# A change to a kernel

A Trainium2 kernel in Tile for eight cores. Each change is traced through the code before it is run; then its result is given, and at the end why.

## The inputs

From the reference program:

~~~python
D_MODEL = 2048
BATCH = 1
SEQ = 256
DEPTH = 1
HEAD_DIM = 128
MIX_WIDTH = D_MODEL
GDN_WIDTH = MIX_WIDTH // 2
MOBA_WIDTH = MIX_WIDTH - GDN_WIDTH
GDN_HEADS = GDN_WIDTH // HEAD_DIM
MOBA_HEADS = MOBA_WIDTH // HEAD_DIM
CONV_WIDTH = 4
GDN_CHUNK = 64
MOBA_BLOCK = 256
MOBA_TOPK = 3
MOBA_QCHUNK = 16
MEM_LEN = 256
MEM_HEADS = 4
MEM_WIDTH = MEM_HEADS * HEAD_DIM
D_FF = 4 * D_MODEL
NORM_EPS = 1e-6
IN_SPLITS = (GDN_WIDTH, GDN_WIDTH, GDN_WIDTH, GDN_WIDTH, GDN_HEADS, GDN_HEADS,
             MOBA_WIDTH, MOBA_WIDTH, MOBA_WIDTH)
IN_WIDTH = sum(IN_SPLITS)
kernel_name = 'hybrid_gdn_moba_block'
F32 = jnp.float32
_drawn_inputs = setup_float32
def setup_float32(seed: int = 0) -> dict:
    key = jax.random.key(0)
    ks = jax.random.split(key, 24)
    nrm = lambda kk, shape, fan_in: jax.random.normal(kk, shape, F32) * fan_in ** -0.5
    gain = lambda kk, n: 1.0 + 0.02 * jax.random.normal(kk, (DEPTH, n), F32)
    dt = jnp.exp(jax.random.uniform(ks[5], (DEPTH, GDN_HEADS), F32, np.log(1e-3), np.log(1e-1)))
    return {
        'x': jax.random.normal(ks[0], (BATCH, SEQ, D_MODEL), F32),
        'mem': jax.random.normal(ks[1], (BATCH, MEM_LEN, D_MODEL), F32),
        'pre_mix_norm': gain(ks[2], D_MODEL),
        'w_in': nrm(ks[3], (DEPTH, D_MODEL, IN_WIDTH), D_MODEL),
        'conv_w': nrm(ks[4], (DEPTH, CONV_WIDTH, 3 * GDN_WIDTH), CONV_WIDTH),
        'a_log': jnp.log(jax.random.uniform(ks[6], (DEPTH, GDN_HEADS), F32, 1.0, 16.0)),
        'dt_bias': dt + jnp.log(-jnp.expm1(-dt)),
        'gdn_norm_w': gain(ks[7], HEAD_DIM),
        'w_out': nrm(ks[8], (DEPTH, MIX_WIDTH, D_MODEL), MIX_WIDTH),
        'post_mix_norm': gain(ks[9], D_MODEL),
        'pre_mem_norm': gain(ks[10], D_MODEL),
        'mem_kv_norm': gain(ks[11], D_MODEL),
        'w_mq': nrm(ks[12], (DEPTH, D_MODEL, MEM_WIDTH), D_MODEL),
        'w_mk': nrm(ks[13], (DEPTH, D_MODEL, MEM_WIDTH), D_MODEL),
        'w_mv': nrm(ks[14], (DEPTH, D_MODEL, MEM_WIDTH), D_MODEL),
        'w_mo': nrm(ks[15], (DEPTH, MEM_WIDTH, D_MODEL), MEM_WIDTH),
        'post_mem_norm': gain(ks[16], D_MODEL),
        'pre_mlp_norm': gain(ks[17], D_MODEL),
        'w_up': nrm(ks[18], (DEPTH, D_MODEL, D_FF), D_MODEL),
        'w_down': nrm(ks[19], (DEPTH, D_FF, D_MODEL), D_FF),
        'post_mlp_norm': gain(ks[20], D_MODEL),
    }
def setup_float32(seed=0):
    import zlib
    import numpy as np
    out = dict(_drawn_inputs(seed))
    spreads = {}
    factors = {'gdn_norm_w': 4.431,
     'post_mix_norm': 3.825,
     'pre_mem_norm': 4.91,
     'mem_kv_norm': 3.389,
     'post_mem_norm': 45.393,
     'pre_mlp_norm': 51.857,
     'post_mlp_norm': 86.044}
    for name, (base, spread) in spreads.items():
        noise = np.random.default_rng([zlib.crc32(name.encode()), seed]).standard_normal(out[name].shape)
        drawn = base * np.exp(spread * noise) if base else spread * noise
        out[name] = __import__('jax').numpy.asarray(drawn.astype(out[name].dtype))
    for name, factor in factors.items():
        out[name] = (out[name] * factor).astype(out[name].dtype)
    return out
def setup_inputs():
    return {k: jnp.asarray(v).astype(jnp.bfloat16) for k, v in setup_float32(0).items()}
~~~

## The kernel

This version passes the check below. Parts that the changes do not touch are left out, as marked.

~~~python
import ml_dtypes
import numpy as np
import concourse.bass as bass
from concourse import mybir
F32 = mybir.dt.float32
BF = mybir.dt.bfloat16
HF = mybir.dt.float16
ACT = mybir.ActivationFunctionType
ALU = mybir.AluOpType
AX = mybir.AxisListType
S8 = ("core_a", "core_b", "hbm")
EPS = 1e-6
NEG = -1e30
D = 2048
T = 256
def input_shard_spec():
    return {
        "mem": (None, "hbm", None),
        "w_mk": (None, None, ("core_a", "core_b")),
        "w_mv": (None, None, ("core_a", "core_b")),
        "w_up": (None, None, S8),
        "w_down": (None, S8, None),
    }
class Bank:
    def __init__(self, make):
        self.make, self.tile, self.left, self.free_at, self.prev = make, None, 0, None, None
    def __getitem__(self, k):
        if self.tile is None:
            self.tile = self.make()
        return self.tile[k]
class Sched:
    LAT = {"P": 0.2, "A": 0.15, "V": 0.15, "G": 0.15, "X": 0.0}
    def __init__(self, t0):
        self.ops, self.wr, self.t0 = [], {}, t0
    def op(self, eng, dur, fn, r=(), w=(), ps=(), need=1, at=0.0):
        o = dict(i=len(self.ops), eng=eng, dur=dur, fn=fn, deps=[], ps=list(ps), need=need, at=at, succ=[])
        for t in r:
            assert t in self.wr, t
            for d in self.wr[t]:
                if d not in o["deps"]:
                    o["deps"].append(d)
        for t in w:
            self.wr.setdefault(t, []).append(o["i"])
        for b in o["ps"]:
            b.left += 1
            if eng == "P":
                if b.prev is not None and b.prev not in o["deps"]:
                    o["deps"].append(b.prev)
                b.prev = o["i"]
        for d in o["deps"]:
            self.ops[d]["succ"].append(o["i"])
        self.ops.append(o)
        return o
    def arrive(self, tok, at):
        self.op("X", 0.0, None, w=[tok], at=at)
    def run(self):
        ops = self.ops
        for o in reversed(ops):
            o["cp"] = o["dur"] + max([ops[x]["cp"] + self.LAT[o["eng"]] for x in o["succ"]], default=0.0)
        nd = [len(o["deps"]) for o in ops]
        ready = [o["i"] for o in ops if nd[o["i"]] == 0]
        free = {}
        banks = 8
        rel = []
        while ready:
            best = {}
            starts = {}
            for i in ready:
                o = ops[i]
                t = max(free.get(o["eng"], self.t0), o["at"]) if o["eng"] != "X" else o["at"]
                for d in o["deps"]:
                    p = ops[d]
                    lat = self.LAT[p["eng"]]
                    if p["eng"] == "P" and o["eng"] == "P":
                        lat = 0.0
                    t = max(t, p["end"] + lat)
                new = [b for b in o["ps"] if b.free_at is None and not getattr(b, "live", False)]
                if new:
                    live = sorted(rel)
                    tb = t
                    k = 0
                    avail = banks - sum(1 for x in live if x > tb)
                    while avail < o["need"] and k < len(live):
                        if live[k] > tb and live[k] != float("inf"):
                            tb = live[k]
                        avail = banks - sum(1 for x in live if x > tb)
                        k += 1
                    if avail < o["need"]:
                        continue
                    t = tb
                starts[i] = t
            assert starts, "no op can take a PSUM bank"
            tmin = min(starts.values())
            first = min((i for i in starts if starts[i] <= tmin + 1e-9), key=lambda i: -ops[i]["cp"])
            eng = ops[first]["eng"]
            i = max((i for i in starts if ops[i]["eng"] == eng and starts[i] <= tmin + 0.03), key=lambda i: ops[i]["cp"])
            o = ops[i]
            o["start"] = starts[i]
            o["end"] = o["start"] + o["dur"]
            if eng != "X":
                free[eng] = o["end"] if eng != "V" and eng != "A" else o["end"] + 0.01
            for b in o["ps"]:
                if not getattr(b, "live", False):
                    b.live = True
                    b.slot = len(rel)
                    rel.append(float("inf"))
                b.left -= 1
                b.last = max(getattr(b, "last", 0.0), o["end"])
                if b.left == 0:
                    rel[b.slot] = b.last + 0.2
            if o["fn"] is not None:
                o["fn"]()
            ready.remove(i)
            for x in o["succ"]:
                nd[x] -= 1
                if nd[x] == 0:
                    ready.append(x)
        assert all("end" in o for o in ops)
def _consts():
    i = np.arange(128)
# ... lines 121 to 126 left out
    def neg(mask):
        return np.where(mask, 0.0, NEG).astype(np.float32)
# ... lines 129 to 138 left out
def _pack(d, dt):
    off, parts, n = {}, [], 0
    for k, v in d.items():
        off[k] = (n, v.shape[1])
        parts.append(v)
        n += v.shape[1]
    return off, np.ascontiguousarray(np.concatenate(parts, axis=1).astype(dt)), n
def kernel(tc, ins, outs):
    nc = tc.nc
    PE, DVE, SC, PL, SP = nc.tensor, nc.vector, nc.scalar, nc.gpsimd, nc.sync
    ET = mybir.EngineType
# ... lines 150 to 153 left out
    foff, farr, fn = _pack(ffd, np.float32)
# ... lines 155 to 163 left out
        nc.allow_non_contiguous_dma(reason="small loads"),
    ):
        def ps(shape=(128, 512), dt=F32):
            return psp.tile(list(shape), dt, tag="ps", name="pst")
        def sb(shape, dt, name, **kw):
            return pool.tile(list(shape), dt, name=name, tag=kw.pop("tag", name), **kw)
        SC.preload_act_table_set("natural_log_exp_and_others")
        epst = sb([128, 1], F32, "epst")
        PL.memset(epst[:], EPS)
        def rsq(dst, src, scale=1.0):
            SC.activation(dst, src, ACT.Ln, bias=epst[:, 0:1], scale=scale)
            SC.activation(dst, dst, ACT.Exp, scale=-0.5)
        def sigm(dst, src, nscale):
            SC.activation(dst, src, ACT.Exp, scale=nscale)
            SC.activation(dst, dst, ACT.Ln, bias=1.0)
            SC.activation(dst, dst, ACT.Exp, scale=-1.0)
        pid = SP.partition_id()
        pida = SC.partition_id()
        wup = sb([128, 16, 1024], BF, "wup")
        wupf = wup[:].rearrange("p k c -> p (k c)").bitcast(F32)
        ntemp = [0]
        def tf(n=256):
            ntemp[0] += n
            assert ntemp[0] <= 6656
            return wupf[:, 8192 - ntemp[0]:8192 - ntemp[0] + n]
        def tfh(*shape):
            n = int(np.prod(shape))
            t = tf(n // 2).bitcast(HF)
            return t.rearrange("p (a b) -> p a b", b=shape[-1]) if len(shape) > 1 else t
        paced = []
        def wload(out, in_, depth=3):
            i = SP.dma_start(out=out, in_=in_)
            if len(paced) >= depth:
                tc.add_manual_dep(i.ins, paced[-depth].ins.name, mybir.DependencyInfo(
                    mybir.DependencyClass.Sync, mybir.DependencyReason.DATA), reason="pace")
            paced.append(i)
            return i
        x_sb = sb([128, 2, D], BF, "x_sb", tag="xm")
        xv = ins["x"][0].rearrange("(j p) d -> p j d", p=128)
        wrow = sb([16, 128], BF, "wrow")
        crow = sb([12, 128], BF, "crow")
        cbh = sb([128, bn + hn], BF, "cbh")
# ... lines 206 to 209 left out
        hdr = sb([128, 9], F32, "hdr")
        wi = ins["w_in"][0].rearrange("(k p) c -> p k c", p=128)
        win = sb([128, 7, 16, 128], BF, "win", tag="big1")
        order = [("k", 1024), ("v", 2048), ("q", 0), ("mk", 5136), ("mq", 4112), ("z", 3072), ("mv", 6160)]
        W = {nm: win[:, gi] for gi, (nm, off) in enumerate(order)}
        offs = dict(order)
        def load_w(nm):
            SP.dma_start(out=W[nm], in_=wi[:, :, bass.ds(pid * 128 + offs[nm], 128)])
        SC.dma_start(out=wrow[:], in_=ins["pre_mix_norm"][0].rearrange("(k p) -> k p", p=128))
        SC.dma_start(out=crow[:], in_=ins["conv_w"][0].rearrange("t (g c) -> g t c", g=3)[:, :, bass.ds(pida * 128, 128)])
        for qd in range(4):
            SP.dma_start(out=x_sb[:, :, 512 * qd:512 * (qd + 1)], in_=xv[:, :, 512 * qd:512 * (qd + 1)])
        SP.dma_start(out=w16[:], in_=wi[:, :, 4096:4112])
        load_w("k")
        SC.dma_start(out=hdr[:], in_=hd_d[bass.ds(pida, 1), :].broadcast_to([128, 9]))
        SC.dma_start(out=hsc[:, 0:1], in_=ins["a_log"][0:1, bass.ds(pida, 1)].broadcast_to([128, 1]))
        SC.dma_start(out=hsc[:, 1:2], in_=ins["dt_bias"][0:1, bass.ds(pida, 1)].broadcast_to([128, 1]))
        SP.dma_start(out=cbh[:], in_=cb_d[:])
        load_w("v")
        load_w("q")
        load_w("mk")
        gnw = sb([128, 1], BF, "gnw")
        SP.dma_start(out=gnw[:], in_=ins["gdn_norm_w"][0].rearrange("(p o) -> p o", o=1))
        load_w("mq")
        load_w("z")
        wout = sb([128, 2, D], BF, "wout")
        wload(wout[:, 0], ins["w_out"][0][bass.ds(pid * 128, 128), :])
        load_w("mv")
        wload(wout[:, 1], ins["w_out"][0][bass.ds(pid * 128 + 1024, 128), :])
        cf = sb([128, fn], F32, "cf")
        SP.dma_start(out=cf[:], in_=cf_d[:])
        xo = sb([128, 512], BF, "xo")
        nw = {}
        xr = ins["x"][0].rearrange("(h t) d -> h t d", h=2)
        def load_norm(nm):
            t = sb([128, 512], BF, nm)
            SP.dma_start(out=t[:], in_=ins[nm][0:1, :].rearrange("o (c f) -> c o f", f=512).broadcast_to([4, 32, 512]))
            nw[nm] = t
        memw = sb([128, 2, D], BF, "memw", tag="xm")
        mem_sb = memw[:, 0]
        wload(mem_sb, ins["mem"][0])
        kvw = sb([128, 16], BF, "kvw")
        SP.dma_start(out=kvw[:], in_=ins["mem_kv_norm"][0].rearrange("(p k) -> p k", k=16))
        wmk = memw[:, 1].rearrange("p (k c) -> p k c", c=128)
        wload(wmk, ins["w_mk"][0].rearrange("(p k) c -> p k c", k=16))
        wmv = sb([128, 16, 128], BF, "wmv")
        wload(wmv[:], ins["w_mv"][0].rearrange("(p k) c -> p k c", k=16))
        for ch in range(4):
            SP.dma_start(out=xo[32 * ch:32 * ch + 32, :], in_=xr[:, bass.ds(pid * 16, 16), 512 * ch:512 * ch + 512])
        load_norm("post_mix_norm")
        load_norm("pre_mem_norm")
        wmem = sb([128, 2, 4 * D], BF, "wmem")
        wmq = wmem[:, 0].rearrange("p (k c) -> p k c", c=512)
        for i in range(4):
            wload(wmq[:, 4 * i:4 * i + 4], ins["w_mq"][0].rearrange("(k p) c -> p k c", p=128)[:, 4 * i:4 * i + 4])
        wmo = wmem[:, 1].rearrange("p (k c) -> p k c", c=D)
        for i in range(4):
            wload(wmo[:, i], ins["w_mo"][0][128 * i:128 * i + 128, :])
        load_norm("post_mem_norm")
        load_norm("pre_mlp_norm")
        def load_up():
            for i in (0, 2, 4, 6, 1, 3, 5, 7):
                wload(wup[:, 2 * i:2 * i + 2], ins["w_up"][0].rearrange("(k p) c -> p k c", p=128)[:, 2 * i:2 * i + 2])
        def load_dn(a, b):
            for i in range(a, b):
                wload(wdn[i], ins["w_down"][0][128 * i:128 * i + 128, :])
        wdnt = sb([128, 8, D], BF, "wdnt", tag="big1")
        wdn = [wdnt[:, i] for i in range(8)]
        load_norm("post_mlp_norm")
        def CB(nm):
            o, n = boff[nm]
            return cb[:, o:o + n]
        def CF(nm):
            o, n = foff[nm]
            return cf[:, o:o + n]
        def CH(nm):
            o, n = hoff[nm]
            return chf[:, o:o + n]
        kv_all = sb([128, 8, 256], HF, "kv_all")
        r1 = sb([128, 2, D], HF, "r1")
        h3_all = sb([128, 2, 8, 256], BF, "h3_all")
        r2 = r1[:].bitcast(BF)
        o_all = h3_all
        cc_ctx = tc.collective(
            replica_groups=[list(range(8))],
            shared_outs=[kv_all[:], r1[:], h3_all[:]],
            sems=sem_n,
        )
        cc = cc_ctx.__enter__()
        sems = list(cc.sems)
        idt = sb([128, 128], BF, "ident")
        PL.memset(idt[:], 0.0)
        PL.affine_select(out=idt[:], in_=idt[:], pattern=[[-1, 128]], compare_op=ALU.not_equal, fill=1.0, base=0, channel_multiplier=1)
        ident = idt[:]
# ... lines 304 to 311 left out
        PL.affine_select(out=trif[:], in_=onef[:], pattern=[[1, 128]], compare_op=ALU.is_ge, fill=0.0, base=0, channel_multiplier=-1)
# ... lines 313 to 321 left out
        S = Sched(9.5)
        op = S.op
        def bank(shape=(128, 512), dt=F32):
            return Bank(lambda: ps(shape, dt))
        def dP(n, f32=False):
            return max(0.03, n * 0.00052) * (4 if f32 else 1)
        def dV(n):
            return 0.07 + n / 960.0
        def dA(n):
            return 0.07 + n / 1150.0
        def mm(o, l, rh, n, rd, wt, pb, start=True, stop=True, f32=False, need=1, tp=None):
            kw = {} if tp is None else {"tile_position": tp}
            op("P", dP(n, f32), lambda: PE.matmul(o(), l(), rh(), start=start, stop=stop, **kw), r=rd, w=[wt], ps=[pb], need=need)
        def act(dst, src, func, n, rd, wt, pb=(), **kw):
            op("A", dA(n), lambda: SC.activation(dst(), src(), func, **kw), r=rd, w=[wt], ps=pb)
        def rsq_op(dst, src, n, rd, wt, pb=(), scale=1.0):
            op("A", dA(n), lambda: SC.activation(dst, src(), ACT.Ln, bias=epst[:, 0:1], scale=scale), r=rd, w=[wt + "_ln"], ps=pb)
            op("A", dA(n), lambda: SC.activation(dst, dst, ACT.Exp, scale=-0.5), r=[wt + "_ln"], w=[wt])
        def sigm_op(dst, src, nscale, n, rd, wt, pb=()):
            op("A", dA(n), lambda: SC.activation(dst, src(), ACT.Exp, scale=nscale), r=rd, w=[wt + "_e"], ps=pb)
            op("A", dA(n), lambda: SC.activation(dst, dst, ACT.Ln, bias=1.0), r=[wt + "_e"], w=[wt + "_l"])
            op("A", dA(n), lambda: SC.activation(dst, dst, ACT.Exp, scale=-1.0), r=[wt + "_l"], w=[wt])
        def ve(fn, n, rd, wt, pb=()):
            op("V", dV(n), fn, r=rd, w=[wt], ps=pb)
        for tok, at in (("ident", 10.6), ("identf", 11.5), ("wrow", 11.4), ("x0", 11.5), ("x1", 12.3), ("x2", 13.1), ("x3", 13.9), ("crow", 13.5),
                        ("w16", 15.0), ("Wk", 17.9), ("hsc", 17.0), ("hdr", 17.0), ("cbh", 19.0), ("Wv", 21.9), ("Wq", 24.8), ("Wmk", 27.8), ("gnw", 28.0),
                        ("Wmq", 30.7), ("Wz", 33.6), ("wout0", 35.2), ("Wmv", 38.1), ("wout1", 39.7), ("cf", 40.0), ("mem", 41.6), ("kvw", 41.7), ("wmk", 43.2),
                        ("wmv", 44.8), ("xo", 46.5), ("n1", 46.5), ("n2", 46.8), ("wmq", 54.0), ("wmo", 60.0), ("n3", 60.0), ("n4", 60.0)):
            S.arrive(tok, at)
        wcol = sb([128, 28], F32, "wcol")
        b_w, b_c = bank((128, 1024), BF), bank((128, 1024), BF)
        op("P", 0.03, lambda: PE.transpose(b_w[:, 0:16], wrow[:], ident[0:16, 0:16]), r=["wrow", "ident"], w=["pw"], ps=[b_w])
        ve(lambda: DVE.tensor_copy(wcol[:, 0:16], b_w[:, 0:16]), 16, ["pw"], "wcol", [b_w])
        op("P", 0.03, lambda: PE.transpose(b_c[:, 0:12], crow[:], ident[0:12, 0:12]), r=["crow", "ident"], w=["pc_"], ps=[b_c])
        ve(lambda: DVE.tensor_copy(wcol[:, 16:28], b_c[:, 0:12]), 12, ["pc_"], "ccol", [b_c])
        diag = {}
        for gi, nm in ((1, "k"), (2, "v"), (0, "q")):
            diag[nm] = sb([128, 4, 128], HF, "diag_" + nm)
            for tap in range(4):
                op("G", 0.574, lambda nm=nm, gi=gi, tap=tap: PL.tensor_scalar(
                    diag[nm][:, tap], identh, wcol[:, 16 + 4 * gi + tap:17 + 4 * gi + tap], None, ALU.mult), r=["ccol"], w=["diag_" + nm])
        xT = sb([128, 16, T], HF, "xT", tag="send")
# ... lines 364 to 366 left out
        for qd in range(4):
            b = bank((128, 4, T), BF)
            for k4 in range(4):
                for j in range(2):
                    op("P", 0.07, lambda b=b, k4=k4, j=j, kt=4 * qd + k4: PE.transpose(
                        b[:, k4, 128 * j:128 * j + 128], x_sb[:, j, 128 * kt:128 * kt + 128], ident), r=["x%d" % qd, "ident"], w=["pt%d" % qd], ps=[b])
            if qd % 2 == 0:
                op("V", 1.14, lambda b=b, qd=qd: DVE.tensor_tensor(
# ... lines 375 to 385 left out
        XT = ["xT0", "xT1", "xT2", "xT3"]
# ... lines 387 to 394 left out
        def proj(nm):
            b = bank()
            for kt in range(16):
                op("P", dP(256), lambda b=b, kt=kt: PE.matmul(b[:, 0:T], W[nm][:, kt, :], xT[:, kt, :], start=(kt == 0), stop=(kt == 15)),
                   r=["W" + nm, "xT%d" % (kt // 4)], w=["pj_" + nm], ps=[b], need=1 if nm == "k" else 3)
            return b
# ... lines 401 to 431 left out
        R = tf(512).rearrange("p (a b c) -> p a b c", a=2, b=2)
# ... lines 433 to 459 left out
        def raw_op(nm, b):
            ve(lambda: DVE.tensor_tensor(raws[nm][:, 3:3 + T], b[:, 0:T], rbc[:], ALU.mult), 256, ["pj_" + nm, "rbc"], "raw_" + nm, [b])
        def silu_norm(nm, b, dst, scale):
            raw_op(nm, b)
            bc = bank()
# ... lines 465 to 479 left out
        for j in range(2):
# ... lines 481 to 484 left out
            MU = sb([128, 2, 128], HF, "MU%d" % j)
            C = sb([128, 4, 128], HF, "C%d" % j)
# ... lines 487 to 515 left out
        for j in range(2):
            ve(lambda j=j: DVE.tensor_scalar(vb[j][:], sv[:, 128 * j:128 * j + 128], beta[:, j:j + 1], None, ALU.mult), 64, ["sv", "beta"], "vb%d" % j)
        def evac(j, dst, src, n, rd, wt, b, scale=None):
            if j == 0:
                if scale is None:
                    ve(lambda: DVE.tensor_copy(dst, src()), n, rd, wt, [b])
                else:
                    ve(lambda: DVE.tensor_scalar(dst, src(), scale, None, ALU.mult), n, rd, wt, [b])
            else:
                act(lambda: dst, src, ACT.Copy, n, rd, wt, [b], scale=1.0 if scale is None else scale)
        def fl(t):
            return t.rearrange("p a b -> p (a b)")
        TT = []
        for j in range(2):
            MU, X0, C = MUs[j], X0s[j], Cs[j]
            J = str(j)
# ... lines 532 to 553 left out
            for lv in range(4):
                b = bank()
                mm(lambda b=b: b[:, 0:128], lambda C=C, lv=lv: C[:, lv], lambda Dt=Dt: Dt[:, 0], 128, ["C" + J, "D%d" % lv + J], "pY%d" % lv + J, b)
                Y = tfh(128)
# ... lines 558 to 560 left out
                def dstep(b=b, Dt=Dt, Y=Y, n=n, lv=lv):
                    PE.matmul(b[:, 0:128], Dt[:, 1], Y, start=False, stop=(lv == 3))
                    if lv < 3:
                        PE.matmul(b[:, 128:256], Y, Dt[:, 1], start=False, stop=True)
# ... lines 565 to 573 left out
        AT = [sb([128, 128], HF, "AT%d" % j) for j in range(2)]
# ... lines 575 to 589 left out
        PT = sb([128, 3, 128], HF, "PT")
# ... lines 591 to 620 left out
        ve(lambda b=b: DVE.tensor_copy(vn0[:], b[:, 0:128]), 128, ["pu"], "vn0", [b])
        b = bank()
        mm(lambda b=b: b[:, 0:128], lambda: kbg[1][:], lambda: TT[1][:, 0], 128, ["D41", "kbg1"], "pwT", b)
        act(lambda: nwT[:], lambda b=b: b[:, 0:128], ACT.Copy, 128, ["pwT"], "nwT", [b], scale=-1.0)
        b = bank()
        mm(lambda b=b: b[:, 0:128], lambda: ktl[0][:], lambda: vn0[:], 128, ["vn0", "ktl0"], "pS", b)
        ve(lambda b=b: DVE.tensor_copy(S1[:], b[:, 0:128]), 128, ["pS"], "S1", [b])
        b = bank()
        mm(lambda b=b: b[:, 0:128], lambda: TT[1][:, 0], lambda: vb[1][:], 128, ["D41", "vb1"], "pv1a", b, stop=False)
        mm(lambda b=b: b[:, 0:128], lambda: nwT[:], lambda: S1[:], 128, ["pv1a", "nwT", "S1"], "pv1", b, start=False)
        ve(lambda b=b: DVE.tensor_copy(vn1[:], b[:, 0:128]), 128, ["pv1"], "vn1", [b])
        b_o = bank()
        mm(lambda: b_o[:, 0:128], lambda: vn0[:], lambda: AT[0][:], 128, ["vn0", "AT0"], "po0", b_o)
        mm(lambda: b_o[:, 128:256], lambda: S1[:], lambda: qg[:], 128, ["S1", "qg", "po0"], "po1a", b_o, stop=False)
        mm(lambda: b_o[:, 128:256], lambda: vn1[:], lambda: AT[1][:], 128, ["po1a", "vn1", "AT1"], "po", b_o, start=False)
        sqo = sb([128, T], BF, "sq_o")
        act(lambda: sqo[:], lambda: b_o[:, 0:T], ACT.Square, 256, ["po"], "sqo", [b_o], scale=128.0 ** -0.5)
        b = bank()
        mm(lambda b=b: b[:, 0:T], lambda: onesh[:], lambda: sqo[:], 256, ["sqo"], "pno", b)
        rno, on = tf(), tf()
        rsq_op(rno, lambda b=b: b[:, 0:T], 256, ["pno"], "rno", [b])
        ve(lambda: DVE.tensor_tensor(on, b_o[:, 0:T], zr, ALU.mult), 256, ["po", "zg"], "on", [b_o])
        yT = sb([128, 2, T], HF, "yT", tag="junk2")
        ve(lambda: DVE.tensor_tensor(yT[:, 0], on, rno, ALU.mult), 256, ["on", "rno", "ssr"], "yT0")
        mv = sb([128, 2, 128], HF, "mv")
        for j in range(2):
            b = bank()
            for kt in range(16):
                mm(lambda b=b: b[:, 0:128], lambda j=j, kt=kt: xT[:, kt, 128 * j:128 * j + 128], lambda kt=kt: W["mv"][:, kt, :], 128, ["Wmv"] + XT, "pmv%d" % j, b,
                   start=(kt == 0), stop=(kt == 15), need=2)
            if j == 0:
                act(lambda: mv[:, 0], lambda b=b: b[:, 0:128], ACT.Copy, 128, ["pmv0", "rstd"], "mv0", [b], scale=rstd[:, 0:1])
            else:
                ve(lambda b=b: DVE.tensor_scalar(mv[:, 1], b[:, 0:128], rstd[:, 1:2], None, ALU.mult), 128, ["pmv1", "rstd"], "mv1", [b])
        b = bank()
        mm(lambda b=b: b[:, 0:128], lambda: mv[:, 0], lambda: PT[:, 0], 128, ["mv0", "PT0"], "pmo0", b)
        act(lambda: yT[:, 1, 0:128], lambda b=b: b[:, 0:128], ACT.Copy, 128, ["pmo0", "ssr"], "yT10", [b])
        b = bank()
        mm(lambda b=b: b[:, 0:128], lambda: mv[:, 0], lambda: PT[:, 1], 128, ["mv0", "PT1"], "pmo1a", b, stop=False)
        mm(lambda b=b: b[:, 0:128], lambda: mv[:, 1], lambda: PT[:, 2], 128, ["mv1", "pmo1a"], "pmo1", b, start=False)
        ve(lambda b=b: DVE.tensor_copy(yT[:, 1, 128:256], b[:, 0:128]), 128, ["pmo1", "ssr"], "yT11", [b])
        hold = {}
        def mix_ev(h, ch, b):
            if ch == 0 and h == 0:
                hold["mixp"] = sb([128, 2, D], HF, "mixp", tag="send")
            dst = hold["mixp"][:, h, 512 * ch:512 * ch + 512]
            if ch % 2 == 0:
                DVE.tensor_copy(dst, b[:, :])
            else:
                SC.activation(dst, b[:, :], ACT.Copy)
        def mix_send(h):
            inc = cc.remote_dma_broadcast_einops(r1[:, h, :], hold["mixp"][:, h, :], remote_sem=sems[1 + h], rearrange="R (S a) c -> S (R a) c")
            cc.wait_inc(sems[1 + h], inc, acquire=[r1[:, h, :]])
        ALLP = ["pj_" + nm for nm in ("k", "v", "q", "mk", "mq", "z")] + ["pmv0", "pmv1", "pg_0", "pg_1"]
        for h in range(2):
            for ch in range(4):
                b = bank()
                mm(lambda b=b: b[:, :], lambda h=h: yT[:, 0, 128 * h:128 * h + 128], lambda ch=ch: wout[:, 0, 512 * ch:512 * ch + 512], 512,
                   ["yT0", "wout0"] + (["yT11"] if h else []), "pm%d%da" % (h, ch), b, stop=False, need=4 if h == 0 else 1)
                mm(lambda b=b: b[:, :], lambda h=h: yT[:, 1, 128 * h:128 * h + 128], lambda ch=ch: wout[:, 1, 512 * ch:512 * ch + 512], 512,
                   ["yT1%d" % h, "wout1", "pm%d%da" % (h, ch)], "pm%d%d" % (h, ch), b, start=False)
                op("V" if ch % 2 == 0 else "A", 0.6 if ch % 2 == 0 else 0.5, lambda h=h, ch=ch, b=b: mix_ev(h, ch, b),
                   r=["pm%d%d" % (h, ch)] + ALLP + (["mx_first"] if (h, ch) != (0, 0) else []), w=["mix%d" % h] + (["mx_first"] if (h, ch) == (0, 0) else []), ps=[b])
            op("X", 0.1, lambda h=h: mix_send(h), r=["mix%d" % h] + (["sent0"] if h else []), w=["sent%d" % h])
            op("X", 2.6, None, r=["sent%d" % h], w=["r1_%d" % h])
        op("X", 0.1, load_up, r=["yT0", "yT11"], w=["lup"])
        op("X", 0.1, lambda: load_dn(0, 5), r=["lup"], w=["ldn"])
        msq = sb([128, 4], F32, "msq")
        for qd in range(4):
            if qd % 2 == 0:
                op("A", 0.63, lambda qd=qd: SC.activation(junk[:], mem_sb[:, 512 * qd:512 * qd + 512], ACT.Square, accum_out=msq[:, qd:qd + 1]), r=["mem", "ssr"], w=["msq"])
            else:
                op("V", 0.73, lambda qd=qd: DVE.scalar_tensor_tensor(
                    junkm[:], mem_sb[:, 512 * qd:512 * qd + 512], 1.0, mem_sb[:, 512 * qd:512 * qd + 512], ALU.mult, ALU.mult, accum_out=msq[:, qd:qd + 1]), r=["mem", "ssr"], w=["msq"])
        junkm = sb([128, 512], BF, "junkm")
        mrs = sb([128, 1], F32, "mrs")
        ve(lambda: DVE.tensor_reduce(mrs[:], msq[:], AX.X, ALU.add), 4, ["msq"], "mrs0")
# ... lines 698 to 702 left out
        for q4 in range(4):
            b = bank()
            for k4 in range(4):
                mm(lambda b=b, k4=k4: b[:, 128 * k4:128 * k4 + 128], lambda k=4 * q4 + k4: mem_v[:, k, :], lambda: mdg[:], 128, ["mdg", "mem"], "pmt%d" % q4, b, need=4)
            ve(lambda b=b, q4=q4: DVE.tensor_tensor(
                memT[:, 4 * q4:4 * q4 + 4], b[:, :].rearrange("p (a b) -> p a b", b=128),
# ... lines 709 to 711 left out
        for kt in range(16):
            mm(lambda: bK[:, 0:128], lambda kt=kt: wmk[:, kt, :], lambda kt=kt: memT[:, kt, :], 128, ["memT%d" % (kt // 4), "wmk"], "pK", bK, start=(kt == 0), stop=(kt == 15), need=3)
        for kt in range(16):
            mm(lambda: bV[:, 0:128], lambda kt=kt: memT[:, kt, :], lambda kt=kt: wmv[:, kt, :], 128, ["memT%d" % (kt // 4), "wmv"], "pV", bV, start=(kt == 0), stop=(kt == 15), need=3)
        act(lambda: kv[:, 0:128], lambda: bK[:, 0:128], ACT.Copy, 128, ["pK"], "kv", [bK])
        ve(lambda: DVE.tensor_copy(kv[:, 128:256], bV[:, 0:128]), 128, ["pV"], "kv", [bV])
        def kv_send():
            inc = cc.remote_dma_broadcast_einops(kv_all[:], kv[:], remote_sem=sems[0], repeat="R p c -> S p R c")
            cc.wait_inc(sems[0], inc, acquire=[kv_all[:]])
        op("X", 0.1, kv_send, r=["kv", "sent0", "sent1"], w=["kvs"])
        op("X", 2.6, None, r=["kvs"], w=["kv_all"])
        def norm_chain(nm, src, rd, pb=(), scale=1.0, via="A"):
            ss = sb([128, 1], F32, "ss_" + nm)
            op("A", 0.6, lambda: SC.activation(junk[:], src(), ACT.Square, scale=D ** -0.5, accum_out=ss[:]), r=rd, w=["ss_" + nm], ps=pb)
            b = bank()
            mm(lambda: b[:, 0:1], lambda: CF("chsum"), lambda: ss[:], 1, ["ss_" + nm, "cf"], "pss_" + nm, b, f32=True)
            r_ = sb([128, 1], F32, "rr_" + nm)
            rsq_op(r_[:], lambda: b[:, 0:1], 1, ["pss_" + nm], "rr_" + nm, [b], scale)
            return r_
        def own_sum_ops(nm, src, toks):
            b = bank()
            for h in range(2):
                for ch in range(4):
                    op("P", 0.07, lambda b=b, h=h, ch=ch: PE.matmul(
                        b[32 * ch:32 * ch + 32, :], CH("sel%d" % h), src[:, h, 512 * ch:512 * ch + 512], start=(h == 0), stop=(h == 1), tile_position=(0, 32 * ch)),
                        r=[toks[h], "cbh"] + (["ps_%s0" % nm] if h else []), w=["ps_%s%d" % (nm, h)], ps=[b], need=2)
            return b
        def halves(fn, n, rd, wt, pb=()):
            for a in range(2):
                ve(lambda a=a: fn(slice(256 * a, 256 * a + 256)), n // 2, [x + ("_%d" % a if x.endswith("!") else "") for x in rd], wt + "!_%d" % a, pb)
# ... lines 742 to 797 left out
        ve(lambda b=b: DVE.tensor_copy(mpT[:], b[:, 0:256]), 256, ["pmpT"], "mpT", [b])
# ... lines 799 to 807 left out
        def wmo_mm():
            for hd in range(4):
                for ch in range(4):
                    PE.matmul(b2[32 * ch:32 * ch + 32, :], oT[:, 32 * hd:32 * hd + 32], wmo[:, hd, 512 * ch:512 * ch + 512],
                              start=(hd == 0), stop=(hd == 3), tile_position=(0, 32 * ch))
        op("P", 1.72, wmo_mm, r=["oT", "wmo"], w=["pca"], ps=[b2])
        x1w = sb([128, 512], F32, "x1w")
        ve(lambda: DVE.tensor_tensor(w3, nw["post_mem_norm"][:], nw["pre_mlp_norm"][:], ALU.mult), 512, ["n3", "n4"], "w3")
        ve(lambda: DVE.tensor_tensor(x1w[:], x1[:], nw["pre_mlp_norm"][:], ALU.mult), 512, ["x1", "n4"], "x1w")
        rc = norm_chain("c", lambda: b2[:, :], ["pca"], [b2])
        h3 = sb([128, 512], BF, "h3")
        halves(lambda c: DVE.scalar_tensor_tensor(h3f[:, c], b2[:, c], rc[:, 0:1], w3[:, c], ALU.mult, ALU.mult), 512, ["rr_c", "w3"], "h3f", [b2])
        halves(lambda c: DVE.tensor_tensor(h3[:, c], h3f[:, c], x1w[:, c], ALU.add), 512, ["h3f!", "x1w"], "h3")
        h3T = sb([128, 512], BF, "h3T")
        def h3_send(a):
            inc = cc.remote_dma_broadcast_einops(h3_all[:, a], h3T[:, 256 * a:256 * a + 256], remote_sem=sems[3 + a], repeat="R p c -> S p R c")
            cc.wait_inc(sems[3 + a], inc, acquire=[h3_all[:, a]])
        for a in range(2):
            b = bank((128, 256), BF)
            for f in range(2):
                fb = 2 * a + f
                op("P", 0.07, lambda b=b, f=f, fb=fb: PE.transpose(b[:, 128 * f:128 * f + 128], h3[:, 128 * fb:128 * fb + 128], ident), r=["h3!_%d" % a], w=["ph3T%d" % a], ps=[b])
            if a == 0:
                act(lambda: h3T[:, 0:256], lambda b=b: b[:, :], ACT.Copy, 256, ["ph3T0"], "h3T0", [b])
            else:
                ve(lambda b=b: DVE.tensor_copy(h3T[:, 256:512], b[:, :]), 256, ["ph3T1"], "h3T1", [b])
            op("X", 0.1, lambda a=a: h3_send(a), r=["h3T%d" % a] + (["hs0"] if a else []), w=["hs%d" % a])
        op("X", 0.1, lambda: load_dn(5, 8), r=["h3!_0", "h3!_1", "ldn"], w=["ldn2"])
        x2 = sb([128, 512], F32, "x2", tag="da2")
        ve(lambda: DVE.scalar_tensor_tensor(x2[:], b2[:, :], rc[:, 0:1], nw["post_mem_norm"][:], ALU.mult, ALU.mult), 512, ["rr_c", "n3", "ph3T1"], "x2a", [b2])
        ve(lambda: DVE.tensor_tensor(x2[:], x2[:], x1[:], ALU.add), 512, ["x2a", "x1"], "x2")
        r3 = norm_chain("3", lambda: x2[:], ["x2"])
        S.run()
        r3s = sb([128, 2], F32, "r3s")
        DVE.tensor_tensor(r3s[:, 0:1], r3[:], r3[:], ALU.mult)
        DVE.tensor_tensor(r3s[:, 1:2], r3s[:, 0:1], r3s[:, 0:1], ALU.mult)
        wfin = sb([128, 512], F32, "wfin", tag="x1w")
# ... lines 845 to 849 left out
        for a in range(2):
            for mt in range(8):
                for chn in range(4):
                    for f in range(2):
                        kt = 4 * chn + 2 * a + f
                        PE.matmul(up[mt][:, 0:T], wup[:, kt, 128 * mt:128 * mt + 128], hv[:, a, :, f, chn, :],
                                  start=(a == 0 and chn == 0 and f == 0), stop=(a == 1 and chn == 3 and f == 1))
                if a == 1:
                    rl = rls[:, mt % 2]
                    SC.activation(rl, up[mt][:, 0:T], ACT.Relu)
                    DVE.tensor_tensor(
                        actT[:, mt].rearrange("p h r t -> p r h t"),
                        rl.rearrange("p (r h t) -> p r h t", r=8, h=2), rl.rearrange("p (r h t) -> p r h t", r=8, h=2), ALU.mult)
        fp = sb([128, 2, D], BF, "fp", tag="send")
        def f_ev(h, ch, p):
            dst = fp[:, h, 512 * ch:512 * ch + 512]
            if ch % 2 == 0:
                DVE.tensor_copy(dst, p[:])
            else:
                SC.activation(dst, p[:], ACT.Copy)
        def f_send(h, c0, c1, sem):
            inc = cc.remote_dma_broadcast_einops(r2[:, h, c0:c1], fp[:, h, c0:c1], remote_sem=sem, rearrange="R (S a) c -> S (R a) c")
            cc.wait_inc(sem, inc, acquire=[r2[:, h, c0:c1]])
        dn = [ps() for _ in range(4)]
        for mt in range(8):
            for ch in range(4):
                PE.matmul(dn[ch][:], actT[:, mt, 0].rearrange("p r t -> p (r t)"), wdn[mt][:, 512 * ch:512 * ch + 512], start=(mt == 0), stop=(mt == 7))
        for ch in range(4):
            f_ev(0, ch, dn[ch])
        f_send(0, 0, D, sems[5])
        for ch in range(4):
# ... lines 881 to 892 left out
        ssf = sb([128, 1], F32, "ssf")
        SC.activation(junk[:], pf[:], ACT.Square, scale=D ** -0.5, accum_out=ssf[:])
        pcs = ps()
        PE.matmul(pcs[:, 0:1], CF("chsum"), ssf[:], start=True, stop=True)
        rf = sb([128, 1], F32, "rf")
        rsq(rf[:], pcs[:, 0:1], r3s[:, 1:2])
        x3f = sb([128, 512], F32, "x3f", tag="x1w2")
        x3 = sb([128, 512], BF, "x3", tag="h2")
        for a in range(2):
            c = slice(256 * a, 256 * a + 256)
            DVE.scalar_tensor_tensor(x3f[:, c], pf[:, c], rf[:, 0:1], wfin[:, c], ALU.mult, ALU.mult)
            DVE.tensor_tensor(x3[:, c], x3f[:, c], x2[:, c], ALU.add)
            inc = cc.remote_dma_broadcast_einops(o_all[:, a], x3[:, c], remote_sem=sems[8 + a], repeat="R p c -> S p R c")
            cc.wait_inc(sems[8 + a], inc, acquire=[o_all[:, a]])
        ms.__exit__(None, None, None)
        cc_ctx.__exit__(None, None, None)
        ov = out[0].rearrange("(h r t) d -> h t r d", h=2, r=8)
        n = 0
        for a in range(2):
            for ch in range(4):
                for h in range(2):
                    eng = SP if n % 2 == 0 else SC
                    n += 1
                    eng.dma_start(out=ov[h][:, :, 512 * ch + 256 * a:512 * ch + 256 * a + 256], in_=o_all[32 * ch + 16 * h:32 * ch + 16 * h + 16, a])
~~~

## The check

Each version is built for the chip and then run in the instruction-level simulator with its race detector on. The run must end, and the outputs must be finite and agree with the reference within bounds. A version can fail by a data race, a semaphore race, a deadlock, NaN or inf, wrong values, a read of memory that it has not written, or a refusal by the build. The simulator fills memory that was never written with NaN and refuses most reads of bytes that still belong to an earlier tile. Tile gives a tile its slot at its first write; tiles of one tag take their slots in the order in which the code first writes them, while other ready work may be reordered; a deadlock over slots is found when the kernel is built. The race detector takes semaphore waits and drains, with what follows from them, as order. Queue order serves between TensorE's matmuls and transposes, except in the row-tile case below; on another engine it does not order a compute instruction's write after an earlier compute instruction's read, whatever the distance. It also counts as data races, when nothing orders them, two engines on one PSUM bank and 32-partition quadrant, reads included; two matmuls from different row tiles of one tiling mode into one bank and quadrant; and two Pool instructions in which different Q7 cores both read or both write the same 16 partitions, the cores being counted from each operand's start partition. A wait on an engine's compute instruction covers its earlier compute instructions. Most reads of SBUF or PSUM bytes last written under another tensor's name are refused, padding included.

## Change 1, to the kernel above

~~~diff
--- before.py
+++ after.py
@@ -191,8 +191,13 @@
             t = tf(n // 2).bitcast(HF)
             return t.rearrange("p (a b) -> p a b", b=shape[-1]) if len(shape) > 1 else t
         paced = []
-        def wload(out, in_, depth=3):
+        def after(i, j):
+            tc.add_manual_dep(i.ins, j.ins.name, mybir.DependencyInfo(
+                mybir.DependencyClass.Sync, mybir.DependencyReason.DATA), reason="order")
+        def wload(out, in_, depth=3, gate=None):
             i = SP.dma_start(out=out, in_=in_)
+            if gate is not None:
+                after(i, gate)
             if len(paced) >= depth:
                 tc.add_manual_dep(i.ins, paced[-depth].ins.name, mybir.DependencyInfo(
                     mybir.DependencyClass.Sync, mybir.DependencyReason.DATA), reason="pace")
@@ -240,7 +245,6 @@
         SP.dma_start(out=cf[:], in_=cf_d[:])
         xo = sb([128, 512], BF, "xo")
         nw = {}
-        xr = ins["x"][0].rearrange("(h t) d -> h t d", h=2)
         def load_norm(nm):
             t = sb([128, 512], BF, nm)
             SP.dma_start(out=t[:], in_=ins[nm][0:1, :].rearrange("o (c f) -> c o f", f=512).broadcast_to([4, 32, 512]))
@@ -255,7 +259,7 @@
         wmv = sb([128, 16, 128], BF, "wmv")
         wload(wmv[:], ins["w_mv"][0].rearrange("(p k) c -> p k c", k=16))
         for ch in range(4):
-            SP.dma_start(out=xo[32 * ch:32 * ch + 32, :], in_=xr[:, bass.ds(pid * 16, 16), 512 * ch:512 * ch + 512])
+            SP.dma_start(out=xo[32 * ch:32 * ch + 32, :], in_=ins["x"][0][bass.ds(pid * 32, 32), 512 * ch:512 * ch + 512])
         load_norm("post_mix_norm")
         load_norm("pre_mem_norm")
         wmem = sb([128, 2, 4 * D], BF, "wmem")
@@ -263,13 +267,14 @@
         for i in range(4):
             wload(wmq[:, 4 * i:4 * i + 4], ins["w_mq"][0].rearrange("(k p) c -> p k c", p=128)[:, 4 * i:4 * i + 4])
         wmo = wmem[:, 1].rearrange("p (k c) -> p k c", c=D)
-        for i in range(4):
-            wload(wmo[:, i], ins["w_mo"][0][128 * i:128 * i + 128, :])
-        load_norm("post_mem_norm")
-        load_norm("pre_mlp_norm")
-        def load_up():
-            for i in (0, 2, 4, 6, 1, 3, 5, 7):
-                wload(wup[:, 2 * i:2 * i + 2], ins["w_up"][0].rearrange("(k p) c -> p k c", p=128)[:, 2 * i:2 * i + 2])
+        def load_mo(gate):
+            for i in range(4):
+                wload(wmo[:, i], ins["w_mo"][0][128 * i:128 * i + 128, :], gate=gate if i == 0 else None)
+            load_norm("post_mem_norm")
+            load_norm("pre_mlp_norm")
+        def load_up(ii, gate=None):
+            for i in ii:
+                wload(wup[:, 2 * i:2 * i + 2], ins["w_up"][0].rearrange("(k p) c -> p k c", p=128)[:, 2 * i:2 * i + 2], gate=gate if i == ii[0] else None)
         def load_dn(a, b):
             for i in range(a, b):
                 wload(wdn[i], ins["w_down"][0][128 * i:128 * i + 128, :])
@@ -346,8 +351,13 @@
         for tok, at in (("ident", 10.6), ("identf", 11.5), ("wrow", 11.4), ("x0", 11.5), ("x1", 12.3), ("x2", 13.1), ("x3", 13.9), ("crow", 13.5),
                         ("w16", 15.0), ("Wk", 17.9), ("hsc", 17.0), ("hdr", 17.0), ("cbh", 19.0), ("Wv", 21.9), ("Wq", 24.8), ("Wmk", 27.8), ("gnw", 28.0),
                         ("Wmq", 30.7), ("Wz", 33.6), ("wout0", 35.2), ("Wmv", 38.1), ("wout1", 39.7), ("cf", 40.0), ("mem", 41.6), ("kvw", 41.7), ("wmk", 43.2),
-                        ("wmv", 44.8), ("xo", 46.5), ("n1", 46.5), ("n2", 46.8), ("wmq", 54.0), ("wmo", 60.0), ("n3", 60.0), ("n4", 60.0)):
+                        ("wmv", 44.8), ("xo", 46.5), ("n1", 46.5), ("n2", 46.8), ("wmq", 54.0), ):
             S.arrive(tok, at)
+        b_d = bank()
+        for i in range(26):
+            op("P", 0.25, lambda: PE.matmul(b_d[:, 0:512], ident, cbz[:], start=True, stop=True), r=["ident"], w=["dummy"], ps=[b_d], at=10.6 + 0.26 * i)
+        cbz = sb([128, 512], BF, "cbz", tag="junkm")
+        PL.memset(cbz[:], 0.0)
         wcol = sb([128, 28], F32, "wcol")
         b_w, b_c = bank((128, 1024), BF), bank((128, 1024), BF)
         op("P", 0.03, lambda: PE.transpose(b_w[:, 0:16], wrow[:], ident[0:16, 0:16]), r=["wrow", "ident"], w=["pw"], ps=[b_w])
@@ -641,7 +651,9 @@
         rsq_op(rno, lambda b=b: b[:, 0:T], 256, ["pno"], "rno", [b])
         ve(lambda: DVE.tensor_tensor(on, b_o[:, 0:T], zr, ALU.mult), 256, ["po", "zg"], "on", [b_o])
         yT = sb([128, 2, T], HF, "yT", tag="junk2")
-        ve(lambda: DVE.tensor_tensor(yT[:, 0], on, rno, ALU.mult), 256, ["on", "rno", "ssr"], "yT0")
+        def yO(br):
+            return yT[:, br].rearrange("p (h s t) -> p s h t", s=8, h=2)
+        ve(lambda: DVE.tensor_tensor(yO(0), on.rearrange("p (s h t) -> p s h t", s=8, h=2), rno.rearrange("p (s h t) -> p s h t", s=8, h=2), ALU.mult), 256, ["on", "rno", "ssr"], "yT0")
         mv = sb([128, 2, 128], HF, "mv")
         for j in range(2):
             b = bank()
@@ -654,11 +666,11 @@
                 ve(lambda b=b: DVE.tensor_scalar(mv[:, 1], b[:, 0:128], rstd[:, 1:2], None, ALU.mult), 128, ["pmv1", "rstd"], "mv1", [b])
         b = bank()
         mm(lambda b=b: b[:, 0:128], lambda: mv[:, 0], lambda: PT[:, 0], 128, ["mv0", "PT0"], "pmo0", b)
-        act(lambda: yT[:, 1, 0:128], lambda b=b: b[:, 0:128], ACT.Copy, 128, ["pmo0", "ssr"], "yT10", [b])
+        act(lambda: yO(1)[:, 0:4], lambda b=b: b[:, 0:128].rearrange("p (s h t) -> p s h t", s=4, h=2), ACT.Copy, 128, ["pmo0", "ssr"], "yT10", [b])
         b = bank()
         mm(lambda b=b: b[:, 0:128], lambda: mv[:, 0], lambda: PT[:, 1], 128, ["mv0", "PT1"], "pmo1a", b, stop=False)
         mm(lambda b=b: b[:, 0:128], lambda: mv[:, 1], lambda: PT[:, 2], 128, ["mv1", "pmo1a"], "pmo1", b, start=False)
-        ve(lambda b=b: DVE.tensor_copy(yT[:, 1, 128:256], b[:, 0:128]), 128, ["pmo1", "ssr"], "yT11", [b])
+        ve(lambda b=b: DVE.tensor_copy(yO(1)[:, 4:8], b[:, 0:128].rearrange("p (s h t) -> p s h t", s=4, h=2)), 128, ["pmo1", "ssr"], "yT11", [b])
         hold = {}
         def mix_ev(h, ch, b):
             if ch == 0 and h == 0:
@@ -667,7 +679,7 @@
             if ch % 2 == 0:
                 DVE.tensor_copy(dst, b[:, :])
             else:
-                SC.activation(dst, b[:, :], ACT.Copy)
+                hold["ev%d" % h] = SC.activation(dst, b[:, :], ACT.Copy)
         def mix_send(h):
             inc = cc.remote_dma_broadcast_einops(r1[:, h, :], hold["mixp"][:, h, :], remote_sem=sems[1 + h], rearrange="R (S a) c -> S (R a) c")
             cc.wait_inc(sems[1 + h], inc, acquire=[r1[:, h, :]])
@@ -678,13 +690,13 @@
                 mm(lambda b=b: b[:, :], lambda h=h: yT[:, 0, 128 * h:128 * h + 128], lambda ch=ch: wout[:, 0, 512 * ch:512 * ch + 512], 512,
                    ["yT0", "wout0"] + (["yT11"] if h else []), "pm%d%da" % (h, ch), b, stop=False, need=4 if h == 0 else 1)
                 mm(lambda b=b: b[:, :], lambda h=h: yT[:, 1, 128 * h:128 * h + 128], lambda ch=ch: wout[:, 1, 512 * ch:512 * ch + 512], 512,
-                   ["yT1%d" % h, "wout1", "pm%d%da" % (h, ch)], "pm%d%d" % (h, ch), b, start=False)
+                   ["yT10", "yT11", "wout1", "pm%d%da" % (h, ch)], "pm%d%d" % (h, ch), b, start=False)
                 op("V" if ch % 2 == 0 else "A", 0.6 if ch % 2 == 0 else 0.5, lambda h=h, ch=ch, b=b: mix_ev(h, ch, b),
                    r=["pm%d%d" % (h, ch)] + ALLP + (["mx_first"] if (h, ch) != (0, 0) else []), w=["mix%d" % h] + (["mx_first"] if (h, ch) == (0, 0) else []), ps=[b])
             op("X", 0.1, lambda h=h: mix_send(h), r=["mix%d" % h] + (["sent0"] if h else []), w=["sent%d" % h])
             op("X", 2.6, None, r=["sent%d" % h], w=["r1_%d" % h])
-        op("X", 0.1, load_up, r=["yT0", "yT11"], w=["lup"])
-        op("X", 0.1, lambda: load_dn(0, 5), r=["lup"], w=["ldn"])
+        op("X", 0.1, lambda: load_mo(hold["ev1"]), r=["sent1"], w=["wmo", "n3", "n4"])
+        op("X", 0.1, lambda: load_up((0, 2, 4, 6)), r=["yT0", "yT10", "yT11", "wmo"], w=["lup"])
         msq = sb([128, 4], F32, "msq")
         for qd in range(4):
             if qd % 2 == 0:
@@ -830,9 +842,10 @@
             if a == 0:
                 act(lambda: h3T[:, 0:256], lambda b=b: b[:, :], ACT.Copy, 256, ["ph3T0"], "h3T0", [b])
             else:
-                ve(lambda b=b: DVE.tensor_copy(h3T[:, 256:512], b[:, :]), 256, ["ph3T1"], "h3T1", [b])
+                ve(lambda b=b: hold.__setitem__("h3e", DVE.tensor_copy(h3T[:, 256:512], b[:, :])), 256, ["ph3T1"], "h3T1", [b])
             op("X", 0.1, lambda a=a: h3_send(a), r=["h3T%d" % a] + (["hs0"] if a else []), w=["hs%d" % a])
-        op("X", 0.1, lambda: load_dn(5, 8), r=["h3!_0", "h3!_1", "ldn"], w=["ldn2"])
+        op("X", 0.1, lambda: load_up((1, 3, 5, 7), hold["h3e"]), r=["hs1", "lup"], w=["lup2"])
+        op("X", 0.1, lambda: load_dn(0, 8), r=["lup2"], w=["ldn2"])
         x2 = sb([128, 512], F32, "x2", tag="da2")
         ve(lambda: DVE.scalar_tensor_tensor(x2[:], b2[:, :], rc[:, 0:1], nw["post_mem_norm"][:], ALU.mult, ALU.mult), 512, ["rr_c", "n3", "ph3T1"], "x2a", [b2])
         ve(lambda: DVE.tensor_tensor(x2[:], x2[:], x1[:], ALU.add), 512, ["x2a", "x1"], "x2")
@@ -906,11 +919,9 @@
             cc.wait_inc(sems[8 + a], inc, acquire=[o_all[:, a]])
         ms.__exit__(None, None, None)
         cc_ctx.__exit__(None, None, None)
-        ov = out[0].rearrange("(h r t) d -> h t r d", h=2, r=8)
-        n = 0
+        ov = out[0].rearrange("(r q) d -> q r d", r=8)
         for a in range(2):
             for ch in range(4):
-                for h in range(2):
-                    eng = SP if n % 2 == 0 else SC
-                    n += 1
-                    eng.dma_start(out=ov[h][:, :, 512 * ch + 256 * a:512 * ch + 256 * a + 256], in_=o_all[32 * ch + 16 * h:32 * ch + 16 * h + 16, a])
+                eng = SP if ch % 2 == 0 else SC
+                c0 = 512 * ch + 256 * a
+                eng.dma_start(out=ov[:, :, c0:c0 + 256], in_=o_all[32 * ch:32 * ch + 32, a])
~~~

### Trace

1. Hunks in order.
 - `after` is new, and `wload` gains `gate`.
 - `xr` goes; `xo` loads rows `pid*32` to `pid*32+32`.
 - The `wmo` loads and two norm loads become `load_mo(gate)`; `load_up` takes a tuple.
 - Arrivals `wmo`, `n3`, `n4` go. 26 dummy matmuls are added on bank `b_d`, reading `cbz` (tag `junkm`).
 - `yT` columns are permuted through `yO`.
 - `mix_ev` stores `ev1`; the second `mm` of each pair reads `yT10` and `yT11`.
 - X ops: `load_mo`, then `load_up((0, 2, 4, 6))`; after h3, `load_up((1, 3, 5, 7))` and `load_dn(0, 8)`.
 - The output DMAs use a new `ov`, eight in all.

2. Names in deferred code. `hold["ev1"]` and `hold["h3e"]` stand inside lambdas, so they are read during `S.run()`. Is each set first? `load_mo` reads token `sent1`, which needs `mix1`, written by all four h=1 evacuations, two of which (ch 1, 3) set `ev1`. The second `load_up` reads `hs1`, which needs `h3T1`, whose lambda performs the `__setitem__`. Both keys exist before use. `cbz` is bound and memset before `S.run()`.

3. Token assertions. `op` asserts `t in self.wr`. `wmo`, `n3`, `n4` are now registered by the `load_mo` op, created before the printed readers (the first `load_up`, `wmo_mm`, `w3`, `x1w`, `x2a`). `lup2` precedes its reader. `ldn` disappears together with its one printed reader. Lines 742 to 797 are left out and may read tokens; those created there come after `load_mo` in any case. `nw["post_mem_norm"]` and `nw["pre_mlp_norm"]` are now filled during the run; printed uses are lambdas whose ops read `n3` or `n4`.

4. Dummies: op i has `at=10.6 + 0.26 * i`, so the first is at 10.6, the middle (i=13) at 13.98, the last at 17.1. Each writes `b_d[:, 0:512]`, 512 fp32, exactly 2 KiB, one bank. Operands: bf16 `ident` (128 by 128) and bf16 `cbz` (128 by 512), both in SBUF, both written on GpSimd before the run. Legal under the Trainium skill's PSUM page: TensorE writes only PSUM, at most 512 fp32 in a bank. Every matmul has `start=True`, and nothing reads `b_d`, so no accumulation matters. All writes come from one engine, at row tile 0.

5. Can `b_d` starve the banks? It stays `inf` in `rel` until all 26 ops are emitted. They need no further bank and depend only on `ident` and the previous dummy, so they always become schedulable. Then `rel` is about 17.35 plus 0.2. A bank counts as free only when its ops have been emitted, so at most eight unfinished tiles exist in emission order. A slot cycle is excluded.

6. `junkm`: `cbz` is first written by `PL.memset(cbz[:], 0.0)` in setup. `junkm` is first written by the odd `msq` ops, which need `mem` at 41.6, long after the dummies are emitted. Both are [128, 512] bf16, so the slot does not grow. With a single slot `junkm` waits on dummy reads that lie earlier in program order, and those wait only on the memset and `ident`. No cycle forms. The odd `msq` op writes all 512 columns of `junkm` and the printed code never reads it back.

7. Token permutation. `yO` views column index (h s t) as [p, s, h, t] with t=16, so token 32s+16h+t goes to column 128h+16s+t. Token 0 goes to column 0; token 100 (s=3, h=0, t=4) to 52; token 255 (s=7, h=1, t=15) to 255. For branch 1 the ACT half covers tokens 0 to 127 (s 0 to 3): columns 0-63 and 128-191. The DVE half covers s 4 to 7: columns 64-127 and 192-255. Disjoint and complete. Shapes agree: [128,4,2,16] on both sides of each copy, [128,8,2,16] for the three multiply operands. Three free dimensions fit; the DVE state page names the layout of three 3-D patterns.

8. Readers of `yT`. The h=0 stationary operand is columns 0-127, now written by both branch-1 copies, so the emission order must follow both. `["yT10", "yT11", "wout1", ...]` does that; the first matmul reads only branch 0, covered by `yT0`. Tile's tracked writes supply the actual waits.

9. Delivery. Row 16S+a of `mixp[:, h]` is token 32S+16h+a, and `"R (S a) c -> S (R a) c"` gives it to core S. On the receiving side `xo` partition 32ch+q holds token 32pid+q. Does local q equal 16h+a? Before the change partitions ran (h, 16 rows), so `sel` maps half h, row a to q=16h+a; the constants are left out, but local order is not altered. The token is then 32pid+16h+a on both sides. For pid=7 the load reads rows 224 to 255, in bounds, and the [32,512] shapes match.

10. Later stages: `h3_all` is indexed by rank and local q; `actT` splits (r h t), again local q=16h+t, and the down-projection sends half h back by S. None carries a global token. The output view `"(r q) d -> q r d"` gives token 32r+q, matching rank r's q. Source `o_all[32*ch:32*ch+32, a]` is [32,8,256]; the target is [32,8,256] at column 512ch+256a. Eight DMAs cover 2048 columns once each. Disjoint.

11. `wup` aliases. `tf` may use fp32 columns 1536 to 8191; load i covers 1024i to 1024i+1023. Could a load precede a temporary's use? The even loads now wait in emission for `yT0`, `yT10`, `yT11` and `wmo`, later than before; the odd ones come later still. The last printed temporaries, `on` and `rno`, are consumed by `yT0`. Tile orders those reads against the writes. After the run the a=0 matmuls use kt=4chn and 4chn+1, pairs i=2chn, all even and loaded; a=1 uses the odd ones.

12. `wdnt`. The old `load_dn(5, 8)` waited on `h3!`, which hints that scratch may live in that tile; its definition is left out. Now all eight loads come after `lup2`, after `hs1`, after both `h3T` halves, hence after both `h3!` tokens. `win` shares tag `big1`; its reads are in `ALLP`, and `sent1` needs those, so the eight loads follow them.

13. Gates and cycles. The first `wmo` DMA waits on `ev1`, already emitted, and paces on the third-last earlier load. The loads `ev1` needs (`wout`, `win`) were written on SP earlier. Likewise `h3e` needs `wmo` and the norms, all emitted before the DMA it gates. Every manual edge points backwards in program order, so blocking the in-order SP queue closes no loop.

14. Weighing: no fault found on any schedule. The riskiest new access is the h=0 read of permuted `yT`, closed by its tokens `yT10` and `yT11` and the matching `ov`. Remaining doubt lies in left-out lines and the manual edges onto compute instructions. The forecast is a pass.

Verdict before the run: it passes the check (chance of passing: 85 in 100).

### Result

The version deadlocked.

~~~text
concourse.bass_interp.DeadlockException: Deadlock detected!
Tile junkm_264 (needed by I-774, InstTensorScalarPtr from kernel.py::705) is waiting for a slot of tag 'junkm' (without tag= or offset=, a tile's tag is its name) of pool 'sb' (bufs=1); all of that tag's slots are held by cbz_194.
If the tiles on a line above must be live at the same time, raise bufs= for their tag or give some of them another tag.
Core 0, ins I-787, InstTensorReduce from kernel.py::607 deadlocked waiting for instruction I-774, InstTensorScalarPtr from kernel.py::705 to start in instruction I-787
Core 0, ins I-793, InstTensorCopy from kernel.py::641 deadlocked waiting for instruction I-787, InstTensorReduce from kernel.py::607 to start in instruction I-793
Core 0, ins I-795, InstTensorScalarPtr from kernel.py::666 deadlocked waiting for instruction I-793, InstTensorCopy from kernel.py::641 to start in instruction I-795
Core 0, ins I-796, InstActivation from kernel.py::341 deadlocked waiting for instruction I-787, InstTensorReduce from kernel.py::607 to complete in instruction I-796
Core 0, ins I-799, InstTensorScalarPtr from kernel.py::705 deadlocked waiting for instruction I-774, InstTensorScalarPtr from kernel.py::705 to complete in instruction I-799
Core 0, ins I-799, InstTensorScalarPtr from kernel.py::705 deadlocked waiting for instruction I-795, InstTensorScalarPtr from kernel.py::666 to start in instruction I-799
Core 0, ins I-800, InstMatmult from kernel.py::339 deadlocked waiting for instruction I-793, InstTensorCopy from kernel.py::641 to complete in instruction I-800
Core 0, ins I-801, InstMatmult from kernel.py::339 deadlocked waiting for instruction I-800, InstMatmult from kernel.py::339 to start in instruction I-801
Core 0, ins I-802, InstActivation from kernel.py::348 deadlocked waiting for instruction I-796, InstActivation from kernel.py::341 to start in instruction I-802
Core 0, ins I-803, InstMatmult from kernel.py::358 deadlocked wai
~~~

## Trying a fix

The message says `junkm_264` needs the only slot of tag `junkm`, held by `cbz_194`. I-774 is the odd `msq` op (line 705). I-787 queues behind it on the Vector engine, I-793 (`vn1`) behind I-787, and PE's I-800 waits for I-793. I-803, the last line before the cut, is a dummy from line 358. It reads `cbz` and stands behind I-800 and I-801 on PE, so the slot cannot be released. Nothing orders the dummies in `Sched`: with no consumer they have low `cp`, lose ties to real PE work, and some are emitted after I-774. The setting line is `cbz = sb(..., tag="junkm")`. A repair must emit every dummy before `junkm`'s first write. Reading token `dummy` in the odd ops does so; a separate tag would cost 1 KiB per partition.

~~~diff
--- before.py
+++ after.py
@@ -704,5 +704,5 @@
             else:
                 op("V", 0.73, lambda qd=qd: DVE.scalar_tensor_tensor(
-                    junkm[:], mem_sb[:, 512 * qd:512 * qd + 512], 1.0, mem_sb[:, 512 * qd:512 * qd + 512], ALU.mult, ALU.mult, accum_out=msq[:, qd:qd + 1]), r=["mem", "ssr"], w=["msq"])
+                    junkm[:], mem_sb[:, 512 * qd:512 * qd + 512], 1.0, mem_sb[:, 512 * qd:512 * qd + 512], ALU.mult, ALU.mult, accum_out=msq[:, qd:qd + 1]), r=["mem", "ssr", "dummy"], w=["msq"])
         junkm = sb([128, 512], BF, "junkm")
         mrs = sb([128, 1], F32, "mrs")
~~~

Token `dummy` has 26 writers, so both odd ops are emitted after every reader of `cbz`, and each dummy stands earlier on PE than anything that follows `junkm`. No new tile or byte is added, and no token cycle arises, since dummies read only `ident`. The dummies' `cp` rises, which changes the emission order and bank use. The remaining risk is a second fault in the gated loads or in left-out lines; a pass is likely. Chance of passing: 80 in 100.

The patched version passed the check.

The pass confirms the emission order as the cure, not how many dummies had slipped; the patched version was not run on a chip. The change is kept whole, and the odd `msq` ops give up only being emitted before a dummy. "Nothing orders the dummies" is too strong: `b.prev` chains them and `at` sets earliest times. "A repair must emit every dummy" first is false: a separate tag also removes the slot wait.

## Why change 1 failed

The rule comes from the check's slot rules and the message's `bufs=1`: a later tile of a one-slot tag gets the slot only after the last access to the earlier tile, and an engine's queue must not put that access behind work that waits for the later tile. Before the change the printed lines gave tag `junkm` to one tile only, `junkm` itself, so its first write waited for no `cbz` reader.

On a chip. The build stops while the instructions are being ordered, so no program exists and nothing reaches a chip.

The trace in hindsight. Step 6 went wrong. It says the odd `msq` ops come "long after the dummies are emitted" and that dummy reads "lie earlier in program order". That takes `at` for the issue time. Its "those wait only on the memset and `ident`" leaves out the work that stands before a dummy in the TensorE queue, so "No cycle forms" is false as well. Step 5 made the same assumption with "`rel` is about 17.35", although its PSUM conclusion is not what the message contradicts.

The printed `run` shows the gap: `t = max(free.get(o["eng"], self.t0), o["at"])` gives only a lower limit, and `max(..., key=lambda i: ops[i]["cp"])` puts an op with a longer path first when it can start within 0.03 of the earliest start. In the failing version the last dummy has `cp` 0.25, the first 11.5 (26 × 0.25 plus 25 × the 0.2 of `LAT["P"]`). Nothing bounded the delay, so the order against the first `junkm` write had to be treated as open. Exactly how many dummies slipped depends partly on left-out PE work.

Step 13 followed manual edges and the SP queue, and did not take the slot wait through the VectorE and TensorE queues. Step 14's "no fault found on any schedule" falls with step 6. The patched version passed, so the rest of the change held in this check.

To carry over. When filler work on a list-scheduled engine reads a tile that shares a one-slot tag, check that its last read is sure to be emitted before the next tile's first write, or at least cannot stand in its queue behind work that waits for that write. An earliest-start time with a low priority gives no such bound; a dependency does.
